# A change to a kernel

A Trainium2 kernel in Tile. Each change is traced through the code before it is run; then its result is given, and at the end why.

## The inputs

From the reference program:

~~~python
D_MODEL = 2048
BATCH = 1
SEQ = 256
DEPTH = 1
DEC_BATCH = 8
DEC_SEQ = 16
PAST_LEN = 512
CHUNK = 64
Q_BLOCK = 128
EPS = 1e-6
MLA_HEADS = 8
Q_LORA = 512
KV_LORA = 512
NOPE_DIM = 128
ROPE_DIM = 64
V_DIM = 128
ROPE_THETA = 10000.0
MLA_SCALE = (NOPE_DIM + ROPE_DIM) ** -0.5
GLA_HEADS = 4
GLA_DK = 128
GLA_DV = 256
GATE_RANK = 16
GATE_TAU = 16.0
MLA_WIDTH = MLA_HEADS * V_DIM
GLA_WIDTH = GLA_HEADS * GLA_DV
MIX_WIDTH = MLA_WIDTH + GLA_WIDTH
IN_SPLITS = (Q_LORA, KV_LORA, ROPE_DIM, GLA_HEADS * GLA_DK, GLA_HEADS * GLA_DK, GLA_WIDTH, GATE_RANK, GLA_WIDTH)
D_IN = Q_LORA + KV_LORA + ROPE_DIM + 2 * GLA_HEADS * GLA_DK + GLA_WIDTH + GATE_RANK + GLA_WIDTH
D_FF = -(-8 * D_MODEL // (3 * 256)) * 256
PLE_DIM = 256
kernel_name = "hybrid_mla_gla_streaming_step"
_drawn_inputs = setup_inputs
def setup_inputs(seed: int = 0) -> dict:
    key = jax.random.key(seed)
    ks = jax.random.split(key, 32)
    def nrm(k, shape, scale):
        return jax.random.normal(k, shape, jnp.float32) * scale
    def gain(k, n):
        return 1.0 + 0.05 * jax.random.normal(k, (DEPTH, n), jnp.float32)
    return {
        "x_prompt": nrm(ks[0], (BATCH, SEQ, D_MODEL), 1.0),
        "x_sample": nrm(ks[1], (DEC_BATCH, DEC_SEQ, D_MODEL), 1.0),
        "cache_ckv": nrm(ks[2], (DEPTH, DEC_BATCH, PAST_LEN, KV_LORA), 1.0),
        "cache_krope": nrm(ks[3], (DEPTH, DEC_BATCH, PAST_LEN, ROPE_DIM), 1.0),
        "state_gla": nrm(ks[4], (DEPTH, DEC_BATCH, GLA_HEADS, GLA_DK, GLA_DV), 2.0),
        "p_prompt": nrm(ks[5], (DEPTH, BATCH, SEQ, PLE_DIM), 1.0),
        "p_sample": nrm(ks[6], (DEPTH, DEC_BATCH, DEC_SEQ, PLE_DIM), 1.0),
        "g_pre_mix": gain(ks[7], D_MODEL),
        "w_in": nrm(ks[8], (DEPTH, D_MODEL, D_IN), D_MODEL ** -0.5),
        "g_q": gain(ks[9], Q_LORA),
        "w_uq": nrm(ks[10], (DEPTH, Q_LORA, MLA_HEADS * (NOPE_DIM + ROPE_DIM)), Q_LORA ** -0.5),
        "w_uk": nrm(ks[11], (DEPTH, KV_LORA, MLA_HEADS, NOPE_DIM), KV_LORA ** -0.5),
        "g_kv": gain(ks[12], KV_LORA),
        "w_ga": nrm(ks[13], (DEPTH, GATE_RANK, GLA_HEADS * GLA_DK), GATE_RANK ** -0.5),
        "b_ga": nrm(ks[14], (DEPTH, GLA_HEADS * GLA_DK), 0.1),
        "w_uv": nrm(ks[15], (DEPTH, KV_LORA, MLA_HEADS, V_DIM), KV_LORA ** -0.5),
        "g_gla": gain(ks[16], GLA_DV),
        "w_out": nrm(ks[17], (DEPTH, MIX_WIDTH, D_MODEL), MIX_WIDTH ** -0.5),
        "g_post_mix": gain(ks[18], D_MODEL),
        "g_pre_ffn": gain(ks[19], D_MODEL),
        "w_gate": nrm(ks[20], (DEPTH, D_MODEL, D_FF), D_MODEL ** -0.5),
        "w_up": nrm(ks[21], (DEPTH, D_MODEL, D_FF), D_MODEL ** -0.5),
        "w_down": nrm(ks[22], (DEPTH, D_FF, D_MODEL), D_FF ** -0.5),
        "g_post_ffn": gain(ks[23], D_MODEL),
        "w_ple": nrm(ks[24], (DEPTH, PLE_DIM, D_MODEL), PLE_DIM ** -0.5),
        "w_ple_gate": nrm(ks[25], (DEPTH, D_MODEL, D_MODEL), D_MODEL ** -0.5),
    }
def setup_inputs(seed=0):
    import zlib
    import numpy as np
    out = dict(_drawn_inputs(seed))
    spreads = {}
    factors = {'g_q': 6.184}
    for name, (base, spread) in spreads.items():
        noise = np.random.default_rng([zlib.crc32(name.encode()), seed]).standard_normal(out[name].shape)
        drawn = base * np.exp(spread * noise) if base else spread * noise
        out[name] = __import__('jax').numpy.asarray(drawn.astype(out[name].dtype))
    for name, factor in factors.items():
        out[name] = (out[name] * factor).astype(out[name].dtype)
    return out
~~~

## The kernel

This version passes the check below. Parts that the changes do not touch are left out, as marked.

~~~python
from contextlib import ExitStack
import numpy as np
import concourse.bass as bass
import concourse.tile as tile
from concourse import mybir
from concourse._compat import with_exitstack
F32 = mybir.dt.float32
F32R = mybir.dt.float32r
AF = mybir.ActivationFunctionType
ALU = mybir.AluOpType
AX = mybir.AxisListType
P = 128
DM = 2048
TP = 256
NB = 8
LB = 16
TS = NB * LB
T = TP + TS
NK = DM // P
PAST = 512
EPS = 1e-6
CKV = 512
NOPE = 128
ROPE = 64
NH = 8
GH = 4
DV = 256
FF = 5632
NFF = FF // P
FGROUPS = (8, 8, 8, 8, 8, 4)
SCALE = float((NOPE + ROPE) ** -0.5)
QG_SCALE = float(128 ** -0.5)
LEVELS = ((64, 32, 16, 8, 4, 2, 1), (64, 32, 16, 8, 4, 2, 1), (8, 4, 2, 1))
LV = (64, 32, 16, 8, 4, 2, 1)
C_ID, C_ONE, C_SW, C_UP, C_US = 0, 128, 256, 384, 512
C_LV = 640
C_SM = C_LV + 64 * len(LV)
C_COS = C_SM + 256
C_SIN = C_COS + T
C_DUP = C_SIN + T
C_DSW = C_DUP + 128
C_PAR = C_DSW + 128
NCST = C_PAR + 2
G_PRE, G_POST, G_FPRE, G_FPOST, G_Q, G_KV, G_GLA = 0, 16, 32, 48, 64, 68, 72
NG = 74
@with_exitstack
def layer(ctx: ExitStack, tc: tile.TileContext, I, O):
    nc = tc.nc
    pe, dve, act, pool, sp = nc.tensor, nc.vector, nc.scalar, nc.gpsimd, nc.sync
    const = ctx.enter_context(tc.tile_pool(name="const", bufs=1))
    stream = ctx.enter_context(tc.tile_pool(name="stream", bufs=3))
    acts = ctx.enter_context(tc.tile_pool(name="acts", bufs=1))
    psum = ctx.enter_context(tc.tile_pool(name="psum", bufs=8, space=bass.MemoryType.PSUM))
    def bank(name):
        return psum.tile([P, 512], F32, name=name, tag="b")
    def load(src, cols, parts=P):
        raw = stream.tile([P, 2048], F32, name="raw", tag="raw")
        sp.dma_start(out=raw[:parts, :cols], in_=src)
        return raw
    def split(raw, cols, step=1024):
        out = []
        for c in range(0, cols, step):
            n = min(step, cols - c)
            h = stream.tile([P, 1024], F32R, name="wh", tag="wh")
            l = stream.tile([P, 1024], F32R, name="wl", tag="wl")
            act.copy(out=h[:, :n], in_=raw[:, c:c + n])
            dve.tensor_tensor(out=l[:, :n], in0=raw[:, c:c + n], in1=h.bitcast(F32)[:, :n], op=ALU.subtract)
            out.append((h, l))
        return out
    def weights(src, cols=2048, step=1024):
        with tc.high_priority(offset=PRIO):
            return split(load(src, cols), cols, step)
    def mm3(out, w, a, start, stop):
        pe.matmul(out, lhsT=w[0], rhs=a[0], start=start, stop=False)
        pe.matmul(out, lhsT=w[0], rhs=a[1], start=False, stop=False)
        pe.matmul(out, lhsT=w[1], rhs=a[0], start=False, stop=stop)
    def at(hl, *idx):
        return hl[0][idx], hl[1][idx]
    def to_hl(hl, idx, src):
        h, l = at(hl, *idx)
        act.copy(out=h, in_=src)
        dve.tensor_tensor(out=l, in0=src, in1=h.bitcast(F32), op=ALU.subtract)
    PRIO = 3000
    gains = const.tile([P, NG], F32, name="gains")
    sp.dma_start(out=gains, in_=I["gains"])
    cst = const.tile([P, NCST], F32, name="cst")
    epst = const.tile([P, 3], F32, name="epst")
# ... lines 88 to 90 left out
    ident = cst[:, C_ID:C_ID + P]
    ones = cst[:, C_ONE:C_ONE + P]
    def g(col, n=0):
        return gains[:, col + n:col + n + 1]
    def rstd(out, total, n, logscale=False):
        act.activation(out=out, in_=total, func=AF.Ln, scale=1.0 / n, bias=epst[:, 0:1])
        if logscale:
            act.activation(out=out, in_=out, func=AF.Exp, scale=-0.5, bias=epst[:, 2:3])
        else:
            act.activation(out=out, in_=out, func=AF.Exp, scale=-0.5)
    def col_sums(src, width, name):
        ps = bank(name)
        pe.matmul(ps[:, :width], lhsT=ones, rhs=src, start=True, stop=True)
        return ps[:, :width]
    def act_pair(name):
        h = acts.tile([P, NK, T], F32R, name=name + "h", tag="ah")
        l = acts.tile([P, NK, T], F32R, name=name + "l", tag="al")
        return h, l
    def gemm(out, subs, a, nk, m=P, per=8):
        for k in range(nk):
            w = subs[k // per]
            c = (k % per) * m
            mm3(out, at(w, slice(None), slice(c, c + m)), at(a, slice(None), k), k == 0, k == nk - 1)
    def gemm_group(srcs, a, name):
        banks = [bank(f"{name}{n}") for n in range(4)]
        for c in range(4):
# ... lines 117 to 121 left out
            for k, n in order:
                w = subs[k // per]
                col = (k % per) * 512 + n * P
                kk = 4 * c + k
                mm3(banks[n][:, :T], at(w, slice(None), slice(col, col + P)), at(a, slice(None), kk),
                    kk == 0, kk == NK - 1)
        return [b[:, :T] for b in banks]
    mla_stack = ExitStack()
    mla = mla_stack.enter_context(tc.tile_pool(name="mla", bufs=1))
    gla_stack = ExitStack()
    gla = gla_stack.enter_context(tc.tile_pool(name="gla", bufs=1))
    def tmp(pl, shape=(P, 512), bufs=6):
        return pl.tile(list(shape), F32, name="tmp", tag="tmp", bufs=bufs)
    a = act_pair("a")
    rx = mla.tile([P, T], F32, name="rx")
    ssx = mla.tile([P, T], F32, name="ssx")
    for c in range(4):
        with tc.high_priority(offset=PRIO):
            xr = load(I["xT"][:, 4 * c:4 * c + 4, :], 4 * T)
        for j in range(4):
            k = 4 * c + j
            xk = xr[:, j * T:(j + 1) * T]
            act.activation(out=a[0][:, k], in_=xk, func=AF.Copy, scale=g(G_PRE, k))
            dve.scalar_tensor_tensor(out=a[1][:, k], in0=xk, scalar=g(G_PRE, k), in1=a[0][:, k].bitcast(F32),
                                     op0=ALU.mult, op1=ALU.subtract)
            if k == 0:
                act.activation(out=ssx, in_=xk, func=AF.Square)
            else:
                sq = tmp(gla)
                act.activation(out=sq[:, :T], in_=xk, func=AF.Square)
                pool.tensor_tensor(out=ssx, in0=ssx, in1=sq[:, :T], op=ALU.add)
        if c == 0:
            sp.dma_start(out=cst, in_=I["cst"])
    rstd(rx, col_sums(ssx, T, "sx"), DM)
    win = iter(range(29))
    def win_tile(name, m=P):
        if m == P:
            subs = weights(I["win"][next(win)])
            ps = bank(name)
            gemm(ps[:, :T], subs, a, NK)
        else:
            subs = weights(I["wmisc"], NK * m, 8 * m)
            ps = bank(name)
            gemm(ps[:m, :T], subs, a, NK, m=m)
        return ps
    qg = gla.tile([P, 3, GH, P], F32, name="qg")
    kg = gla.tile([P, 3, GH, P], F32, name="kg")
    rx3 = rx.rearrange("p (c t) -> p c t", c=3)
    for h, ps in enumerate(gemm_group(I["wqg"], a, "qg")):
        dve.scalar_tensor_tensor(out=qg[:, :, h, :], in0=ps.rearrange("p (c t) -> p c t", c=3), scalar=QG_SCALE,
                                 in1=rx3, op0=ALU.mult, op1=ALU.mult)
    wga = mla.tile([P, 512], F32, name="wga")
    sp.dma_start(out=wga[64:81], in_=I["wga"])
    misc = win_tile("misc", 80)
    kr = mla.tile([64, T], F32, name="kr")
    dve.tensor_tensor(out=kr, in0=misc[0:64, :T], in1=rx[0:64], op=ALU.mult)
    glr = mla.tile([P, T], F32, name="glr")
    dve.memset(glr[64:96], 1.0)
    dve.tensor_tensor(out=glr[64:80], in0=misc[64:80, :T], in1=rx[64:80], op=ALU.mult)
    for h in range(GH):
        ps = win_tile("kg")
        dve.tensor_tensor(out=kg[:, :, h, :], in0=ps[:, :T].rearrange("p (c t) -> p c t", c=3), in1=rx3, op=ALU.mult)
    bc = gla.tile([P, 3, GH, P], F32, name="bc")
    for c in range(3):
        pz = bank("pz")
        pe.matmul(pz, lhsT=glr[64:81, c * P:(c + 1) * P], rhs=wga[64:81], start=True, stop=True)
        e = tmp(gla)
        act.activation(out=e, in_=pz, func=AF.Abs)
        act.activation(out=e, in_=e, func=AF.Exp, scale=-1.0)
        act.activation(out=e, in_=e, func=AF.Ln, bias=epst[:, 1:2])
        la = tmp(gla)
        dve.scalar_tensor_tensor(out=la, in0=pz, scalar=0.0, in1=e, op0=ALU.min, op1=ALU.subtract)
        pb = bank("pb")
        u = cst[:, C_UP:C_UP + P] if c < 2 else cst[:, C_US:C_US + P]
        for h in range(GH):
            pe.matmul(pb[:, h * P:(h + 1) * P], lhsT=la[:, h * P:(h + 1) * P], rhs=u, start=True, stop=True)
        act.copy(out=bc[:, c].rearrange("p h t -> p (h t)"), in_=pb)
    at_ = []
    for c in range(3):
        q2, k2, b2 = (x[:, c].rearrange("p h t -> p (h t)") for x in (qg, kg, bc))
        att = gla.tile([P, GH, P], F32, name="att", tag="att", bufs=3)
        pd = bank("pd")
        for h in range(GH):
            pe.matmul(pd[:, h * P:(h + 1) * P], lhsT=kg[:, c, h, :], rhs=qg[:, c, h, :], start=True, stop=True)
        dve.tensor_tensor(out=att, in0=pd.rearrange("p (h t) -> p h t", h=GH),
                          in1=ident.unsqueeze(1).broadcast_to([P, GH, P]), op=ALU.mult)
        for m in LEVELS[c]:
            nb = 512 // (2 * m)
            d = tmp(gla)
            d3 = d.rearrange("p (x s) -> p x s", s=2 * m)
            b3 = b2.rearrange("p (x s) -> p x s", s=2 * m)
            dve.tensor_tensor(out=d3, in0=b3, in1=b3[:, :, m - 1:m].broadcast_to([P, nb, 2 * m]), op=ALU.subtract)
            act.activation(out=d3[:, :, :m], in_=d3[:, :, :m], func=AF.Exp, scale=-1.0)
            act.activation(out=d3[:, :, m:], in_=d3[:, :, m:], func=AF.Exp)
            ke = tmp(gla)
            dve.tensor_tensor(out=ke, in0=k2, in1=d, op=ALU.mult)
            qe = tmp(gla)
            dve.tensor_tensor(out=qe[:, :256].rearrange("p (x s) -> p x s", s=m),
                              in0=q2.rearrange("p (x s) -> p x s", s=2 * m)[:, :, m:], in1=d3[:, :, m:], op=ALU.mult)
            pl = bank("pl")
            for h in range(GH):
                pe.matmul(pl[:, h * 64:(h + 1) * 64], lhsT=ke[:, h * P:(h + 1) * P], rhs=qe[:, h * 64:(h + 1) * 64],
                          start=True, stop=True)
            lm = cst[:, C_LV + 64 * LV.index(m):C_LV + 64 * LV.index(m) + 64]
            mk = tmp(gla)
            dve.tensor_tensor(out=mk[:, :256].rearrange("p (h t) -> p h t", h=GH),
                              in0=pl[:, :256].rearrange("p (h t) -> p h t", h=GH),
                              in1=lm.unsqueeze(1).broadcast_to([P, GH, 64]), op=ALU.mult)
            a3 = att.rearrange("p h (x s) -> p (h x) s", s=2 * m)[:, :, m:]
            dve.tensor_tensor(out=a3, in0=a3, in1=mk[:, :256].rearrange("p (x s) -> p x s", s=m), op=ALU.add)
        at_.append(att)
    vt = gla.tile([P, 3, GH * DV], F32, name="vt")
    for j in range(8):
        ps = win_tile("v")
        zv = tmp(gla)
        dve.tensor_tensor(out=zv[:, :T], in0=ps[:, :T], in1=rx, op=ALU.mult)
        pt = bank("pt")
        for c in range(3):
            pe.transpose(out=pt[:, c * P:(c + 1) * P], in_=zv[:, c * P:(c + 1) * P], identity=ident)
        act.copy(out=vt[:, :, j * P:(j + 1) * P], in_=pt[:, :T].rearrange("p (c v) -> p c v", c=3))
    def norm4(name, gcol, logscale):
        z = mla.tile([P, 4, T], F32, name=name)
        ss = mla.tile([P, T], F32, name=name + "s", tag="ss", bufs=2)
        for n in range(4):
            ps = win_tile(name)
            dve.tensor_tensor(out=z[:, n], in0=ps[:, :T], in1=rx, op=ALU.mult)
            if n == 0:
                act.activation(out=ss, in_=z[:, n], func=AF.Square)
            else:
                sq = tmp(gla)
                act.activation(out=sq[:, :T], in_=z[:, n], func=AF.Square)
                dve.tensor_tensor(out=ss, in0=ss, in1=sq[:, :T], op=ALU.add)
        rstd(ss, col_sums(ss, T, name + "p"), 512, logscale)
        for n in range(4):
            dve.scalar_tensor_tensor(out=z[:, n], in0=z[:, n], scalar=g(gcol, n), in1=ss, op0=ALU.mult, op1=ALU.mult)
        return z
    ckv = norm4("ckv", G_KV, False)
    sp.dma_start(out=O["ckvT"].rearrange("(n p) t -> p n t", p=P), in_=ckv)
    cqn = norm4("cq", G_Q, True)
    cos, sin = cst[:, C_COS:C_COS + T], cst[:, C_SIN:C_SIN + T]
    krd = mla.tile([P, T], F32, name="krd")
    pdup, psw = bank("pdup"), bank("psw")
    pe.matmul(pdup[:, :T], lhsT=cst[0:64, C_DUP:C_DUP + P], rhs=kr, start=True, stop=True)
    pe.matmul(psw[:, :T], lhsT=cst[0:64, C_DSW:C_DSW + P], rhs=kr, start=True, stop=True)
    kt2 = tmp(gla)
    dve.tensor_tensor(out=krd, in0=pdup[:, :T], in1=cos, op=ALU.mult)
    dve.tensor_tensor(out=kt2[:, :T], in0=psw[:, :T], in1=sin, op=ALU.mult)
    dve.tensor_tensor(out=krd, in0=krd, in1=kt2[:, :T], op=ALU.add)
    sp.dma_start(out=O["krT"], in_=krd[0:64])
    og = gla.tile([P, GH, 2, T], F32, name="og")
    s1 = gla.tile([P, GH, DV], F32, name="s1")
    def decayed_keys(c, last):
        d = tmp(gla)
        d3 = d.rearrange("p (x s) -> p x s", s=last)
        b3 = bc[:, c].rearrange("p h t -> p (h t)").rearrange("p (x s) -> p x s", s=last)
        dve.tensor_tensor(out=d3, in0=b3[:, :, last - 1:last].broadcast_to([P, 512 // last, last]), in1=b3,
                          op=ALU.subtract)
        act.activation(out=d, in_=d, func=AF.Exp)
        dve.tensor_tensor(out=d, in0=d, in1=kg[:, c].rearrange("p h t -> p (h t)"), op=ALU.mult)
        pk = bank("pk")
        for h in range(GH):
            pe.transpose(out=pk[:, h * P:(h + 1) * P], in_=d[:, h * P:(h + 1) * P], identity=ident)
        return pk
    def scaled_queries(c):
        qe = gla.tile([P, GH, P], F32, name="qeb", tag="qeb", bufs=1)
        act.activation(out=qe, in_=bc[:, c], func=AF.Exp)
        dve.tensor_tensor(out=qe, in0=qe, in1=qg[:, c], op=ALU.mult)
        return qe
    def outputs(c, po):
        sl = slice(c * P, (c + 1) * P)
        sq = tmp(gla)
        s3 = sq.rearrange("p (h t) -> p h t", h=GH)
        s4 = tmp(gla)
        for i in range(2):
            o4 = po[i].rearrange("p (h v t) -> p h v t", h=2, v=2)
            oi = og[:, 2 * i:2 * i + 2, :, sl]
            act.copy(out=oi, in_=o4)
            act.activation(out=s4, in_=po[i], func=AF.Square)
            q4 = s4.rearrange("p (h v t) -> p h v t", h=2, v=2)
            dve.tensor_tensor(out=s3[:, 2 * i:2 * i + 2], in0=q4[:, :, 0], in1=q4[:, :, 1], op=ALU.add)
        ro = tmp(gla)
        rstd(ro, col_sums(sq, 512, "so"), DV)
        r3 = ro.rearrange("p (h t) -> p h t", h=GH)
        for v in range(2):
            dve.scalar_tensor_tensor(out=og[:, :, v, sl], in0=og[:, :, v, sl], scalar=g(G_GLA, v), in1=r3,
                                     op0=ALU.mult, op1=ALU.mult)
    for c in range(2):
        if c == 1:
            qe = scaled_queries(1)
        po = []
        for i in range(2):
            pb = bank("po")
            for j in range(4):
                h, v = 2 * i + j // 2, j % 2
                o = pb[:, j * P:(j + 1) * P]
                col = h * DV + v * P
                pe.matmul(o, lhsT=vt[:, c, col:col + P], rhs=at_[c][:, h, :], start=True, stop=c == 0)
                if c == 1:
                    pe.matmul(o, lhsT=s1[:, h, v * P:(v + 1) * P], rhs=qe[:, h, :], start=False, stop=True)
            po.append(pb)
        outputs(c, po)
        pk = decayed_keys(c, P)
        kd = tmp(gla)
        act.copy(out=kd, in_=pk)
        for i in range(2):
            pst = bank("pst")
            for h in (2 * i, 2 * i + 1):
                pe.matmul(pst[:, (h % 2) * DV:(h % 2 + 1) * DV], lhsT=kd[:, h * P:(h + 1) * P],
                          rhs=vt[:, c, h * DV:(h + 1) * DV], start=True, stop=True)
            if c == 0:
                act.copy(out=s1[:, 2 * i:2 * i + 2], in_=pst.rearrange("p (h v) -> p h v", h=2))
            else:
                if i == 0:
                    eb = gla.tile([P, GH], F32, name="eb")
                    act.activation(out=eb, in_=bc[:, 1, :, P - 1], func=AF.Exp)
                for h in (2 * i, 2 * i + 1):
                    dve.scalar_tensor_tensor(out=s1[:, h], in0=s1[:, h], scalar=eb[:, h:h + 1],
                                             in1=pst[:, (h % 2) * DV:(h % 2 + 1) * DV], op0=ALU.mult, op1=ALU.add)
    sp.dma_start(out=O["gla_p"].rearrange("h d v -> d h v"), in_=s1)
    qe = scaled_queries(2)
    pk = decayed_keys(2, LB)
    kde, kdo = tmp(gla), tmp(gla)
    act.activation(out=kde, in_=pk, func=AF.Copy, scale=cst[:, C_PAR:C_PAR + 1])
    act.activation(out=kdo, in_=pk, func=AF.Copy, scale=cst[:, C_PAR + 1:C_PAR + 2])
    ebs = gla.tile([P, GH, NB], F32, name="ebs")
    act.activation(out=ebs, in_=bc[:, 2].rearrange("p h (b t) -> p h b t", t=LB)[:, :, :, LB - 1], func=AF.Exp)
    po = []
    for i in range(2):
        pb = bank("po")
        po.append(pb)
        for h in (2 * i, 2 * i + 1):
            s0 = gla.tile([P, NB, DV], F32, name="s0")
            sp.dma_start(out=s0, in_=I["state"][:, h].rearrange("b d v -> d b v"))
            for v in range(2):
                j = 2 * (h % 2) + v
                o = pb[:, j * P:(j + 1) * P]
                col = h * DV + v * P
                pe.matmul(o, lhsT=vt[:, 2, col:col + P], rhs=at_[2][:, h, :], start=True, stop=False)
                for b in range(NB):
                    pe.matmul(o[:, b * LB:(b + 1) * LB], lhsT=s0[:, b, v * P:(v + 1) * P],
                              rhs=qe[:, h, b * LB:(b + 1) * LB], start=False, stop=b == NB - 1)
            for b2 in range(NB // 2):
                pst = bank("pst")
                rows = slice(32 * b2, 32 * b2 + 32)
                for e in range(2):
                    kd = (kde, kdo)[e]
                    pe.matmul(pst[:, e * DV:(e + 1) * DV], lhsT=kd[rows, h * P:(h + 1) * P],
                              rhs=vt[rows, 2, h * DV:(h + 1) * DV], start=True, stop=True)
                for e in range(2):
                    b = 2 * b2 + e
                    dve.scalar_tensor_tensor(out=s0[:, b], in0=s0[:, b], scalar=ebs[:, h, b:b + 1],
                                             in1=pst[:, e * DV:(e + 1) * DV], op0=ALU.mult, op1=ALU.add)
            sp.dma_start(out=O["gla_s"][:, h].rearrange("b d v -> d b v"), in_=s0)
    outputs(2, po)
    for j in range(8):
        ps = win_tile("r")
        z = tmp(gla)
        dve.tensor_tensor(out=z[:, :T], in0=ps[:, :T], in1=rx, op=ALU.mult)
        act.activation(out=z[:, :T], in_=z[:, :T], func=AF.Silu)
        oj = og[:, j // 2, j % 2]
        dve.tensor_tensor(out=oj, in0=oj, in1=z[:, :T], op=ALU.mult)
    mix = act_pair("mix")
    for j in range(8):
        to_hl(mix, (slice(None), 8 + j), og[:, j // 2, j % 2])
    gla_stack.close()
    at_stack = ExitStack()
    att = at_stack.enter_context(tc.tile_pool(name="attn", bufs=1, reuse_waits="tile"))
    ap_stack = ExitStack()
    att_p = ap_stack.enter_context(tc.tile_pool(name="attp", bufs=1, reuse_waits="tile"))
    cqh = att_p.tile([P, 4, T], F32R, name="cqh")
    cql = att_p.tile([P, 4, T], F32R, name="cql")
    ckh = att_p.tile([P, 4, TP], F32R, name="ckh")
    ckl = att_p.tile([P, 4, TP], F32R, name="ckl")
    for n in range(4):
        to_hl((cqh, cql), (slice(None), n), cqn[:, n])
    for n in range(4):
        to_hl((ckh, ckl), (slice(None), n), ckv[:, n, :TP])
    pt = bank("pt")
    for n in range(4):
        pe.transpose(out=pt[:, n * P:(n + 1) * P], in_=ckv[:, n, TP:], identity=ident)
    ckn = att.tile([P, CKV], F32, name="ckn")
    act.copy(out=ckn, in_=pt)
    qn = att_p.tile([P, NH, TP], F32, name="qn")
    qns = att.tile([P, NH, TS], F32, name="qns")
    qrp = att_p.tile([P, NH, TP], F32, name="qrp")
    pool.memset(qrp, 0.0)
    qrs = att.tile([P, NB, NH, LB], F32, name="qrs")
    dve.memset(qrs, 0.0)
    for cch in range(3):
        for s, w in enumerate(weights(I["wuq"][cch])):
            for n in range(2):
                nt = 4 * cch + 2 * s + n
                ps = bank("uq")
                for k in range(4):
                    col = (4 * n + k) * P
                    mm3(ps[:, :T], at(w, slice(None), slice(col, col + P)), (cqh[:, k], cql[:, k]), k == 0, k == 3)
                if nt < NH:
                    act.copy(out=qn[:, nt], in_=ps[:, :TP])
                    act.copy(out=qns[:, nt], in_=ps[:, TP:T])
                    continue
                j = nt - NH
                qr = tmp(att_p, (P, T), 3)
                act.copy(out=qr[:, :T], in_=ps[:, :T])
                psw = bank("psw")
                pe.matmul(psw[:, :T], lhsT=cst[:, C_SW:C_SW + P], rhs=qr[:, :T], start=True, stop=True)
                q2 = tmp(att_p, (P, T), 3)
                dve.tensor_tensor(out=q2[:, :T], in0=psw[:, :T], in1=sin, op=ALU.mult)
                q1 = tmp(att_p, (P, T), 3)
                dve.tensor_tensor(out=q1[:, :T], in0=qr[:, :T], in1=cos, op=ALU.mult)
                for e in range(2):
                    rows = slice(64 * e, 64 * e + 64)
                    dve.tensor_tensor(out=qrp[rows, 2 * j + e], in0=q1[rows, :TP], in1=q2[rows, :TP], op=ALU.add)
                    dve.tensor_tensor(out=qrs[rows, :, 2 * j + e, :],
                                      in0=q1[rows, TP:T].rearrange("p (b t) -> p b t", t=LB),
                                      in1=q2[rows, TP:T].rearrange("p (b t) -> p b t", t=LB), op=ALU.add)
    smask = cst[:, C_SM:C_SM + 256]
    for hp in range(4):
# ... lines 439 to 442 left out
        kn = att_p.tile([P, 2, TP], F32, name="kn", tag="kn", bufs=2)
# ... lines 444 to 450 left out
        vp = att_p.tile([P, 2, 2 * P], F32, name="vp", tag="vp", bufs=2)
# ... lines 452 to 460 left out
        dve.tensor_copy(out=vp, in_=pv.rearrange("p (c d) -> p c d", c=2))
        pa, pb = bank("pa"), bank("pb")
        for n in range(2):
            h = 2 * hp + n
            oa, ob = pa[:, n * P:(n + 1) * P], pb[:, n * TP:(n + 1) * TP]
            pe.matmul(oa, lhsT=qn[:, h, :P], rhs=kn[:, n, :P], start=True, stop=False)
            pe.matmul(oa, lhsT=qrp[:, h, :P], rhs=krd[:, :P], start=False, stop=True)
            pe.matmul(ob, lhsT=qn[:, h, P:TP], rhs=kn[:, n, :], start=True, stop=False)
            pe.matmul(ob, lhsT=qrp[:, h, P:TP], rhs=krd[:, :TP], start=False, stop=True)
        s = att_p.tile([P, 2, 3 * P], F32, name="s", tag="s", bufs=2)
        views = ((s[:, :, :P], pa[:, :256].rearrange("p (n t) -> p n t", n=2), smask[:, P:], P),
                 (s[:, :, P:], pb.rearrange("p (n t) -> p n t", n=2), smask, TP))
        st = att_p.tile([P, 2, 2, 2], F32, name="st", tag="st", bufs=2)
        for i, (sv, pv_, mv, n) in enumerate(views):
            dve.tensor_tensor(out=sv, in0=pv_, in1=mv.unsqueeze(1).broadcast_to([P, 2, n]), op=ALU.add)
            dve.tensor_reduce(out=st[:, 0, i], in_=sv, op=ALU.max, axis=AX.X)
            dve.tensor_tensor(out=sv, in0=sv, in1=st[:, 0, i].unsqueeze(2).broadcast_to([P, 2, n]), op=ALU.subtract)
        act.activation(out=s, in_=s, func=AF.Exp)
        for i, (sv, _, _, n) in enumerate(views):
            dve.tensor_reduce(out=st[:, 1, i], in_=sv, op=ALU.add, axis=AX.X)
        dve.reciprocal(out=st[:, 1], in_=st[:, 1])
        for i, (sv, _, _, n) in enumerate(views):
            dve.tensor_tensor(out=sv, in0=sv, in1=st[:, 1, i].unsqueeze(2).broadcast_to([P, 2, n]), op=ALU.mult)
        pT = att_p.tile([P, 2, 3, P], F32, name="pT", tag="pT", bufs=2)
        for n in range(2):
            ptr = bank("ptr")
            for j in range(3):
                pe.transpose(out=ptr[:, j * P:(j + 1) * P], in_=s[:, n, j * P:(j + 1) * P], identity=ident)
            act.copy(out=pT[:, n], in_=ptr[:, :3 * P].rearrange("p (j q) -> p j q", j=3))
        po = bank("po")
        for n in range(2):
            vn = slice(n * P, (n + 1) * P)
            o = po[:, n * TP:n * TP + P]
            pe.matmul(o, lhsT=vp[:, 0, vn], rhs=pT[:, n, 0], start=True, stop=True)
            o = po[:, n * TP + P:(n + 1) * TP]
            pe.matmul(o, lhsT=vp[:, 0, vn], rhs=pT[:, n, 1], start=True, stop=False)
            pe.matmul(o, lhsT=vp[:, 1, vn], rhs=pT[:, n, 2], start=False, stop=True)
        to_hl(mix, (slice(None), slice(2 * hp, 2 * hp + 2), slice(0, TP)), po.rearrange("p (n t) -> p n t", n=2))
    ap_stack.close()
    ap_stack = ExitStack()
    att_p = ap_stack.enter_context(tc.tile_pool(name="atts", bufs=1, reuse_waits="tile"))
    ql = att_p.tile([P, 4, NB, NH, LB], F32, name="ql")
    for cch in range(2):
        with tc.high_priority(offset=PRIO):
            w = load(I["wukT"][cch], 2048)
        for n in range(4):
            h = 4 * cch + n
            ps = bank("pql")
            for j in range(4):
                pe.matmul(ps[:, j * P:(j + 1) * P], lhsT=w[:, (4 * n + j) * P:(4 * n + j + 1) * P], rhs=qns[:, h],
                          start=True, stop=True)
            for j in range(4):
                (act.copy if j % 2 else dve.tensor_copy)(
                    out=ql[:, j, :, h, :], in_=ps[:, j * P:(j + 1) * P].rearrange("p (b t) -> p b t", b=NB))
    ol = att_p.tile([P, 4, NH, NB, LB], F32, name="ol")
    NKEY = PAST + LB
    HK = NKEY // 2
    for b in range(NB):
        keys = att_p.tile([P, 5, NKEY], F32, name="keys", tag="keys", bufs=2)
# ... lines 520 to 524 left out
        vals = stream.tile([P, 4, CKV], F32, name="raw", tag="raw")
# ... lines 526 to 534 left out
        st = att_p.tile([P, 8], F32, name="st2", tag="st2", bufs=2)
        dve.tensor_reduce(out=st[:, 0:1], in_=sc[0][:, :HK], op=ALU.max, axis=AX.X)
        dve.tensor_reduce(out=st[:, 1:2], in_=sc[1][:, :HK], op=ALU.max, axis=AX.X)
        dve.tensor_reduce(out=st[:, 2:3], in_=st[:, 0:2], op=ALU.max, axis=AX.X, negate=True)
        p = att_p.tile([P, 5 * P], F32, name="p", tag="p", bufs=2)
        dve.memset(p[:, PAST:], 0.0)
        for n, (dst, src) in enumerate(((p[:, :HK], sc[0][:, :HK]), (p[:, HK:PAST], sc[1][:, :PAST - HK]),
                                        (p[:, PAST + b * LB:PAST + (b + 1) * LB], sc[1][:, PAST - HK:HK]))):
            act.activation(out=dst, in_=src, func=AF.Exp, bias=st[:, 2:3], accum_out=st[:, 3 + n:4 + n])
        dve.tensor_reduce(out=st[:, 6:7], in_=st[:, 3:6], op=ALU.add, axis=AX.X)
        dve.reciprocal(out=st[:, 6:7], in_=st[:, 6:7])
        dve.tensor_scalar(out=p, in0=p, scalar1=st[:, 6:7], scalar2=None, op0=ALU.mult)
        ptr, ptn = bank("ptr"), bank("ptn")
        for j in range(4):
            pe.transpose(out=ptr[:, j * P:(j + 1) * P], in_=p[:, j * P:(j + 1) * P], identity=ident)
        pe.transpose(out=ptn[:, :P], in_=p[:, PAST:], identity=ident)
        pT = att_p.tile([P, 5, P], F32, name="pT2", tag="pT2", bufs=2)
        dve.tensor_copy(out=pT[:, 0:4], in_=ptr.rearrange("p (j q) -> p j q", j=4))
        act.copy(out=pT[:, 4], in_=ptn[:, :P])
        po = bank("pol")
        for j in range(4):
            o = po[:, j * P:(j + 1) * P]
            for k in range(4):
                pe.matmul(o, lhsT=vals[:, k, j * P:(j + 1) * P], rhs=pT[:, k], start=k == 0, stop=False)
            pe.matmul(o, lhsT=ckn[:, j * P:(j + 1) * P], rhs=pT[:, 4], start=False, stop=True)
        for j in range(4):
            (act.copy if j % 2 else dve.tensor_copy)(
                out=ol[:, j, :, b, :], in_=po[:, j * P:(j + 1) * P].rearrange("p (h t) -> p h t", h=NH))
    for cch in range(2):
        with tc.high_priority(offset=PRIO):
            w = load(I["wuv"][cch], 2048)
        ps = bank("puv")
# ... lines 567 to 574 left out
    ffn = ctx.enter_context(tc.tile_pool(name="ffn", bufs=1, reuse_waits="tile"))
    hh = ffn.tile([P, NK, T], F32, name="hh")
    sp.dma_start(out=hh, in_=I["xT"])
    acc = ffn.tile([P, NK, T], F32, name="acc")
    def sq_add(ss, src, first):
        if first:
            act.activation(out=ss, in_=src, func=AF.Square)
        else:
            q = tmp(ffn, (P, T), 6)
            act.activation(out=q, in_=src, func=AF.Square)
            dve.tensor_tensor(out=ss, in0=ss, in1=q, op=ALU.add)
    sm = ffn.tile([P, T], F32, name="sm", tag="sm", bufs=2)
    for n in range(NK):
        ps = bank("mix")[:, :T]
        gemm(ps, weights(I["wout"][n]), mix, NK)
        dve.tensor_copy(out=acc[:, n], in_=ps)
        sq_add(sm, acc[:, n], n == 0)
    def residual(ss, gcol):
        rstd(ss, col_sums(ss, T, "sr"), DM)
        for n in range(NK):
            t = tmp(ffn, (P, T), 6)
            dve.scalar_tensor_tensor(out=t, in0=acc[:, n], scalar=g(gcol, n), in1=ss, op0=ALU.mult, op1=ALU.mult)
            dve.tensor_tensor(out=hh[:, n], in0=hh[:, n], in1=t, op=ALU.add)
            yield n
    f = act_pair("f")
    sf = ffn.tile([P, T], F32, name="sf", tag="sm", bufs=2)
    for n in residual(sm, G_POST):
# ... lines 602 to 606 left out
        else:
            q = tmp(ffn, (P, T), 6)
            act.activation(out=q, in_=hh[:, n], func=AF.Square)
            pool.tensor_tensor(out=sf, in0=sf, in1=q, op=ALU.add)
    rf = ffn.tile([P, T], F32, name="rf")
    first = gemm_group(I["wgu0"], f, "gu")
    rstd(rf, col_sums(sf, T, "sfp"), DM)
    def gated(pg, pu):
        z = tmp(ffn, (P, T), 6)
        dve.tensor_tensor(out=z, in0=pg, in1=rf, op=ALU.mult)
        act.activation(out=z, in_=z, func=AF.Silu)
        y = tmp(ffn, (P, T), 6)
        dve.tensor_tensor(out=y, in0=pu, in1=rf, op=ALU.mult)
        dve.tensor_tensor(out=z, in0=z, in1=y, op=ALU.mult)
        h = ffn.tile([P, T], F32R, name="sh", tag="sh", bufs=10)
        l = ffn.tile([P, T], F32R, name="sl", tag="sl", bufs=10)
        act.copy(out=h, in_=z)
        dve.tensor_tensor(out=l, in0=z, in1=h.bitcast(F32), op=ALU.subtract)
        return h, l
    def gate_up(j):
        if j < 2:
            return gated(first[j], first[2 + j])
        ps = []
        for i in range(2):
            pb = bank("gu")[:, :T]
            gemm(pb, weights(I["wgu"][2 * (j - 2) + i]), f, NK)
            ps.append(pb)
        return gated(*ps)
    sd = ffn.tile([P, T], F32, name="sd", tag="sm", bufs=2)
    todo = list(range(NFF))
# ... lines 637 to 658 left out
    ph = ffn.tile([P, 2, T], F32R, name="ph")
    pl = ffn.tile([P, 2, T], F32R, name="pl")
    pT = load(I["pT"], 2 * T)[:, :2 * T].rearrange("p (k t) -> p k t", k=2)
    for k in range(2):
        to_hl((ph, pl), (slice(None), k), pT[:, k])
    for n in residual(sd, G_FPOST):
        to_hl(h2, (slice(None), n), hh[:, n])
    emb = [ffn.tile([P, T], F32, name="emb", tag="sh" if n % 2 else "sl", bufs=10) for n in range(NK)]
    for c in range(2):
        for s, w in enumerate(weights(I["wple"][c])):
            for n in range(4):
                ps = bank("ple")[:, :T]
                for k in range(2):
                    col = (2 * n + k) * P
                    mm3(ps, at(w, slice(None), slice(col, col + P)), (ph[:, k], pl[:, k]), k == 0, k == 1)
                act.copy(out=emb[8 * c + 4 * s + n], in_=ps)
    first = gemm_group(I["wpg0"], h2, "pg")
    for n in range(NK):
        if n < 4:
            ps = first[n]
        else:
            ps = bank("pg")[:, :T]
            gemm(ps, weights(I["wpg"][n - 4]), h2, NK)
        z = tmp(ffn, (P, T), 6)
        act.activation(out=z, in_=ps, func=AF.Sigmoid)
        dve.tensor_tensor(out=z, in0=z, in1=emb[n], op=ALU.mult)
        dve.tensor_tensor(out=z, in0=z, in1=hh[:, n], op=ALU.add)
        sp.dma_start(out=O["yT"][n * P:(n + 1) * P, :], in_=z)
def _by_out(w):
    k, n = w.shape
    return np.ascontiguousarray(w.reshape(k // P, P, n // P, P).transpose(2, 1, 0, 3)).reshape(n // P, P, k)
def _by_k(w):
    return np.ascontiguousarray(w.reshape(4, 4, P, 512).transpose(0, 2, 1, 3)).reshape(4, P, 2048)
def _packed(w, per):
    t = _by_out(w)
    n, _, k = t.shape
    return np.ascontiguousarray(t.reshape(n // per, per, P, k).transpose(0, 2, 1, 3)).reshape(n // per, P, per * k)
def _constants():
    c = np.zeros((P, NCST), np.float32)
# ... lines 698 to 717 left out
    pos = np.concatenate([np.arange(TP), np.tile(PAST + np.arange(LB), NB)]).astype(np.float32)
# ... lines 719 to 724 left out
    c[:, C_PAR + 1] = (i // LB) % 2 == 1
    return c
def kernel(**inputs):
    import concourse.bacc as bacc
# ... lines 729 to 769 left out
    at = 0
# ... lines 771 to 775 left out
    feeds, I, O = {}, {}, {}
    for name, v in arrays.items():
        v = np.ascontiguousarray(v)
        feeds[f"in_{name}"] = v
        I[name] = nc.dram_tensor(f"in_{name}", v.shape, mybir.dt.from_np(v.dtype), kind="ExternalInput").ap()
    for name, shape in outs.items():
        O[name] = nc.dram_tensor(f"out_{name}", shape, F32, kind="ExternalOutput").ap()
# ... lines 783 to 785 left out
    y, c, k = (np.asarray(r[f"out_{n}"]).T for n in ("yT", "ckvT", "krT"))
    return (
        np.ascontiguousarray(y[:TP]).reshape(1, TP, DM),
        np.ascontiguousarray(y[TP:]).reshape(NB, LB, DM),
# ... lines 790 to 797 left out
~~~

## The check

Each version is built for the chip and then run in the instruction-level simulator with its race detector on. The run must end, and the outputs must be finite and agree with the reference within bounds. A version can fail by a data race, a semaphore race, a deadlock, NaN or inf, wrong values, a read of memory that it has not written, or a refusal by the build. The simulator fills memory that was never written with NaN and refuses most reads of bytes that still belong to an earlier tile. Tile gives a tile its slot at its first write; tiles of one tag take their slots in the order in which the code first writes them, while other ready work may be reordered; a deadlock over slots is found when the kernel is built.

## Change 1, to the kernel above

~~~diff
--- before.py
+++ after.py
@@ -50,9 +50,9 @@
     const = ctx.enter_context(tc.tile_pool(name="const", bufs=1))
     stream = ctx.enter_context(tc.tile_pool(name="stream", bufs=3))
     acts = ctx.enter_context(tc.tile_pool(name="acts", bufs=1))
-    psum = ctx.enter_context(tc.tile_pool(name="psum", bufs=8, space=bass.MemoryType.PSUM))
-    def bank(name):
-        return psum.tile([P, 512], F32, name=name, tag="b")
+    psum = ctx.enter_context(tc.tile_pool(name="psum", bufs=4, space=bass.MemoryType.PSUM))
+    def bank(name, tag="g"):
+        return psum.tile([P, 512], F32, name=name, tag=tag)
     def load(src, cols, parts=P):
         raw = stream.tile([P, 2048], F32, name="raw", tag="raw")
         sp.dma_start(out=raw[:parts, :cols], in_=src)
@@ -99,7 +99,7 @@
         else:
             act.activation(out=out, in_=out, func=AF.Exp, scale=-0.5)
     def col_sums(src, width, name):
-        ps = bank(name)
+        ps = bank(name, "s")
         pe.matmul(ps[:, :width], lhsT=ones, rhs=src, start=True, stop=True)
         return ps[:, :width]
     def act_pair(name):
@@ -132,6 +132,8 @@
     gla = gla_stack.enter_context(tc.tile_pool(name="gla", bufs=1))
     def tmp(pl, shape=(P, 512), bufs=6):
         return pl.tile(list(shape), F32, name="tmp", tag="tmp", bufs=bufs)
+    def ev():
+        return gla.tile([P, T], F32, name="ev", tag="ev", bufs=2)
     a = act_pair("a")
     rx = mla.tile([P, T], F32, name="rx")
     ssx = mla.tile([P, T], F32, name="ssx")
@@ -183,7 +185,7 @@
         dve.tensor_tensor(out=kg[:, :, h, :], in0=ps[:, :T].rearrange("p (c t) -> p c t", c=3), in1=rx3, op=ALU.mult)
     bc = gla.tile([P, 3, GH, P], F32, name="bc")
     for c in range(3):
-        pz = bank("pz")
+        pz = bank("pz", "s")
         pe.matmul(pz, lhsT=glr[64:81, c * P:(c + 1) * P], rhs=wga[64:81], start=True, stop=True)
         e = tmp(gla)
         act.activation(out=e, in_=pz, func=AF.Abs)
@@ -191,7 +193,7 @@
         act.activation(out=e, in_=e, func=AF.Ln, bias=epst[:, 1:2])
         la = tmp(gla)
         dve.scalar_tensor_tensor(out=la, in0=pz, scalar=0.0, in1=e, op0=ALU.min, op1=ALU.subtract)
-        pb = bank("pb")
+        pb = bank("pb", "s")
         u = cst[:, C_UP:C_UP + P] if c < 2 else cst[:, C_US:C_US + P]
         for h in range(GH):
             pe.matmul(pb[:, h * P:(h + 1) * P], lhsT=la[:, h * P:(h + 1) * P], rhs=u, start=True, stop=True)
@@ -200,7 +202,7 @@
     for c in range(3):
         q2, k2, b2 = (x[:, c].rearrange("p h t -> p (h t)") for x in (qg, kg, bc))
         att = gla.tile([P, GH, P], F32, name="att", tag="att", bufs=3)
-        pd = bank("pd")
+        pd = bank("pd", "s")
         for h in range(GH):
             pe.matmul(pd[:, h * P:(h + 1) * P], lhsT=kg[:, c, h, :], rhs=qg[:, c, h, :], start=True, stop=True)
         dve.tensor_tensor(out=att, in0=pd.rearrange("p (h t) -> p h t", h=GH),
@@ -218,7 +220,7 @@
             qe = tmp(gla)
             dve.tensor_tensor(out=qe[:, :256].rearrange("p (x s) -> p x s", s=m),
                               in0=q2.rearrange("p (x s) -> p x s", s=2 * m)[:, :, m:], in1=d3[:, :, m:], op=ALU.mult)
-            pl = bank("pl")
+            pl = bank("pl", "s")
             for h in range(GH):
                 pe.matmul(pl[:, h * 64:(h + 1) * 64], lhsT=ke[:, h * P:(h + 1) * P], rhs=qe[:, h * 64:(h + 1) * 64],
                           start=True, stop=True)
@@ -233,9 +235,9 @@
     vt = gla.tile([P, 3, GH * DV], F32, name="vt")
     for j in range(8):
         ps = win_tile("v")
-        zv = tmp(gla)
+        zv = ev()
         dve.tensor_tensor(out=zv[:, :T], in0=ps[:, :T], in1=rx, op=ALU.mult)
-        pt = bank("pt")
+        pt = bank("pt", "s")
         for c in range(3):
             pe.transpose(out=pt[:, c * P:(c + 1) * P], in_=zv[:, c * P:(c + 1) * P], identity=ident)
         act.copy(out=vt[:, :, j * P:(j + 1) * P], in_=pt[:, :T].rearrange("p (c v) -> p c v", c=3))
@@ -248,7 +250,7 @@
             if n == 0:
                 act.activation(out=ss, in_=z[:, n], func=AF.Square)
             else:
-                sq = tmp(gla)
+                sq = ev()
                 act.activation(out=sq[:, :T], in_=z[:, n], func=AF.Square)
                 dve.tensor_tensor(out=ss, in0=ss, in1=sq[:, :T], op=ALU.add)
         rstd(ss, col_sums(ss, T, name + "p"), 512, logscale)
@@ -260,7 +262,7 @@
     cqn = norm4("cq", G_Q, True)
     cos, sin = cst[:, C_COS:C_COS + T], cst[:, C_SIN:C_SIN + T]
     krd = mla.tile([P, T], F32, name="krd")
-    pdup, psw = bank("pdup"), bank("psw")
+    pdup, psw = bank("pdup", "s"), bank("psw", "s")
     pe.matmul(pdup[:, :T], lhsT=cst[0:64, C_DUP:C_DUP + P], rhs=kr, start=True, stop=True)
     pe.matmul(psw[:, :T], lhsT=cst[0:64, C_DSW:C_DSW + P], rhs=kr, start=True, stop=True)
     kt2 = tmp(gla)
@@ -278,7 +280,7 @@
                           op=ALU.subtract)
         act.activation(out=d, in_=d, func=AF.Exp)
         dve.tensor_tensor(out=d, in0=d, in1=kg[:, c].rearrange("p h t -> p (h t)"), op=ALU.mult)
-        pk = bank("pk")
+        pk = bank("pk", "s")
         for h in range(GH):
             pe.transpose(out=pk[:, h * P:(h + 1) * P], in_=d[:, h * P:(h + 1) * P], identity=ident)
         return pk
@@ -310,7 +312,7 @@
             qe = scaled_queries(1)
         po = []
         for i in range(2):
-            pb = bank("po")
+            pb = bank("po", "s")
             for j in range(4):
                 h, v = 2 * i + j // 2, j % 2
                 o = pb[:, j * P:(j + 1) * P]
@@ -324,7 +326,7 @@
         kd = tmp(gla)
         act.copy(out=kd, in_=pk)
         for i in range(2):
-            pst = bank("pst")
+            pst = bank("pst", "s")
             for h in (2 * i, 2 * i + 1):
                 pe.matmul(pst[:, (h % 2) * DV:(h % 2 + 1) * DV], lhsT=kd[:, h * P:(h + 1) * P],
                           rhs=vt[:, c, h * DV:(h + 1) * DV], start=True, stop=True)
@@ -347,7 +349,7 @@
     act.activation(out=ebs, in_=bc[:, 2].rearrange("p h (b t) -> p h b t", t=LB)[:, :, :, LB - 1], func=AF.Exp)
     po = []
     for i in range(2):
-        pb = bank("po")
+        pb = bank("po", "s")
         po.append(pb)
         for h in (2 * i, 2 * i + 1):
             s0 = gla.tile([P, NB, DV], F32, name="s0")
@@ -361,7 +363,7 @@
                     pe.matmul(o[:, b * LB:(b + 1) * LB], lhsT=s0[:, b, v * P:(v + 1) * P],
                               rhs=qe[:, h, b * LB:(b + 1) * LB], start=False, stop=b == NB - 1)
             for b2 in range(NB // 2):
-                pst = bank("pst")
+                pst = bank("pst", "s")
                 rows = slice(32 * b2, 32 * b2 + 32)
                 for e in range(2):
                     kd = (kde, kdo)[e]
@@ -375,7 +377,7 @@
     outputs(2, po)
     for j in range(8):
         ps = win_tile("r")
-        z = tmp(gla)
+        z = ev()
         dve.tensor_tensor(out=z[:, :T], in0=ps[:, :T], in1=rx, op=ALU.mult)
         act.activation(out=z[:, :T], in_=z[:, :T], func=AF.Silu)
         oj = og[:, j // 2, j % 2]
@@ -396,7 +398,7 @@
         to_hl((cqh, cql), (slice(None), n), cqn[:, n])
     for n in range(4):
         to_hl((ckh, ckl), (slice(None), n), ckv[:, n, :TP])
-    pt = bank("pt")
+    pt = bank("pt", "s")
     for n in range(4):
         pe.transpose(out=pt[:, n * P:(n + 1) * P], in_=ckv[:, n, TP:], identity=ident)
     ckn = att.tile([P, CKV], F32, name="ckn")
@@ -422,7 +424,7 @@
                 j = nt - NH
                 qr = tmp(att_p, (P, T), 3)
                 act.copy(out=qr[:, :T], in_=ps[:, :T])
-                psw = bank("psw")
+                psw = bank("psw", "s")
                 pe.matmul(psw[:, :T], lhsT=cst[:, C_SW:C_SW + P], rhs=qr[:, :T], start=True, stop=True)
                 q2 = tmp(att_p, (P, T), 3)
                 dve.tensor_tensor(out=q2[:, :T], in0=psw[:, :T], in1=sin, op=ALU.mult)
@@ -483,11 +485,11 @@
             dve.tensor_tensor(out=sv, in0=sv, in1=st[:, 1, i].unsqueeze(2).broadcast_to([P, 2, n]), op=ALU.mult)
         pT = att_p.tile([P, 2, 3, P], F32, name="pT", tag="pT", bufs=2)
         for n in range(2):
-            ptr = bank("ptr")
+            ptr = bank("ptr", "s")
             for j in range(3):
                 pe.transpose(out=ptr[:, j * P:(j + 1) * P], in_=s[:, n, j * P:(j + 1) * P], identity=ident)
             act.copy(out=pT[:, n], in_=ptr[:, :3 * P].rearrange("p (j q) -> p j q", j=3))
-        po = bank("po")
+        po = bank("po", "s")
         for n in range(2):
             vn = slice(n * P, (n + 1) * P)
             o = po[:, n * TP:n * TP + P]
@@ -505,7 +507,7 @@
             w = load(I["wukT"][cch], 2048)
         for n in range(4):
             h = 4 * cch + n
-            ps = bank("pql")
+            ps = bank("pql", "s")
             for j in range(4):
                 pe.matmul(ps[:, j * P:(j + 1) * P], lhsT=w[:, (4 * n + j) * P:(4 * n + j + 1) * P], rhs=qns[:, h],
                           start=True, stop=True)
@@ -544,14 +546,14 @@
         dve.tensor_reduce(out=st[:, 6:7], in_=st[:, 3:6], op=ALU.add, axis=AX.X)
         dve.reciprocal(out=st[:, 6:7], in_=st[:, 6:7])
         dve.tensor_scalar(out=p, in0=p, scalar1=st[:, 6:7], scalar2=None, op0=ALU.mult)
-        ptr, ptn = bank("ptr"), bank("ptn")
+        ptr, ptn = bank("ptr", "s"), bank("ptn", "s")
         for j in range(4):
             pe.transpose(out=ptr[:, j * P:(j + 1) * P], in_=p[:, j * P:(j + 1) * P], identity=ident)
         pe.transpose(out=ptn[:, :P], in_=p[:, PAST:], identity=ident)
         pT = att_p.tile([P, 5, P], F32, name="pT2", tag="pT2", bufs=2)
         dve.tensor_copy(out=pT[:, 0:4], in_=ptr.rearrange("p (j q) -> p j q", j=4))
         act.copy(out=pT[:, 4], in_=ptn[:, :P])
-        po = bank("pol")
+        po = bank("pol", "s")
         for j in range(4):
             o = po[:, j * P:(j + 1) * P]
             for k in range(4):
~~~

### Trace

1. The diff, in order.
- Pool `psum`: `bufs=8` becomes `bufs=4`. `bank` gains a `tag` argument, so tag "b" becomes "g" (default) or "s".
- `col_sums` goes to "s".
- New `ev()`: a `gla` tile [128, 384] F32, tag "ev", `bufs=2`.
- `pz`, `pb`, `pd`, `pl` go to "s".
- V loop: `zv` moves to `ev()`, `pt` to "s". `norm4`: `sq` moves to `ev()`.
- `pdup`, `psw`, `pk`, prompt `po`, `pst`, sample `po` and sample `pst` go to "s". R loop: `z` moves to `ev()`.
- Attention: `pt`, `psw`, `ptr`, `po`, `pql`, `ptr`/`ptn`, `pol` go to "s". `misc`, `kg`, `v`, `uq`, `pa`, `pb`, `mix`, `gu`, `ple`, `pg`, `puv` stay on "g".

2. PSUM space. Each tile is [P, 512] F32 = 2048 B, one bank. Two tags of 4 slots make 8 banks, and the Trainium skill's PSUM page gives 8 banks per partition. No third tag is printed; the default covers every left-out `bank(...)` call. The total fits exactly.

3. SBUF space. Growth is 2 * 384 * 4 = 3072 B while `gla` is open, so the total is formed, with small tiles rounded up to 32 B.
- `const`: NCST = 640 + 448 + 256 + 384 + 384 + 128 + 128 + 2 = 2370 words = 9480, rounded to 9504; `gains` 296 to 320; `epst` 32. Sum 9856.
- `stream`: raw 3 * 8192, wh 3 * 4096, wl 3 * 4096 = 49152.
- `acts`: 2 * 16 * 384 * 4 = 49152.
- `mla`: `rx`, `ssx`, `kr`, `glr`, `krd` 7680; `wga` 2048; `ckv` and `cq` 12288; `ss` 3072. Sum 25088.
- `gla`: `qg`, `kg`, `bc`, `att` 24576; `vt` 12288; `og` 12288; `s1` 4096; `qeb` 2048; `s0` 8192; `tmp` 12288; `eb` 32; `ebs` 128; `ev` 3072. Sum 79008.
- Total 9856 + 49152 + 49152 + 25088 + 79008 = 212256 B.
The skill's SBUF page gives 224 − 16 = about 208 KiB usable. The sum lies about 600 B below. The margin is thin, but it holds. `mix = act_pair("mix")` reuses tags "ah" and "al" and adds nothing.

4. The later phases do not grow: `ev` belongs to `gla`, which `gla_stack.close()` ends before `attn` opens. Is `ev()` called after that? Its callers are the V loop, `norm4("ckv")`, `norm4("cq")` and the R loop, all earlier.

5. Contents of `ev`. `zv[:, :T]` is the whole tile, written by the multiply with `rx` before three transposes read columns 0:384. `sq[:, :T]` is written by Square before the add. `z[:, :T]` is written by the multiply, then Silu in place, then read. Every byte read was written under that name. The multiply reads one PSUM operand and one SBUF operand, which is legal on VectorE, and the transposes read SBUF.

6. Which cycle over slots could exist? Each tag hands out slots in code order of first writes, so it suffices that plain program order never needs more live tiles than slots: the earliest unfinished instruction then finds only earlier tiles holding its tag. Remaining steps count live tiles.

7. Tag "g", start. `gemm_group(I["wqg"])` makes four banks: 4 of 4. The four `qg` multiplies read them with `rx3`, and `rx` comes from `col_sums(ssx...)`, now on "s" and earlier in code. So no "g" bank is needed to free the four. `misc` is the fifth and waits for one release; it then serves `kr` and `glr`. Each `kg` and each `v` bank is live one at a time.

8. Tag "s", gates. For c = 0, `pz` is live until `la`, then `pb` until `act.copy` into `bc`: at most 2. `pd` is read once. Each level takes one `pl`; 7 + 7 + 4 = 18 levels rotate through 4 slots, each freed by the `mk` multiply. `pdup` and `psw` are 2.

9. Prompt GLA, c = 1. `po` i = 0 and i = 1 hold 2. Inside `outputs` they are copied and squared, then `so` is written: at most 3. `pk` ends at the copy to `kd`, and each `pst` ends at its copy or its two `scalar_tensor_tensor` reads. So at most 3 of 4 are live.

10. Sample GLA, the riskiest place. `po` 0 is held over h = 0 and h = 1. `s0` has one buffer, so the load for h = 1 waits for h = 0's output DMA, hence for all four `pst` of h = 0. Order on "s": po0, pst, pst, pst, pst (h = 0), four more (h = 1), po1. Can the fourth `pst` be forced onto po0's slot? A strictly cyclic assignment would do that: pst 4 would wait for po0, po0 for s0 of h = 1, and that for pst 4. However, slots are taken from a pool of free slots at first write, not by index. The first `pst` frees its slot after the two updates `in1=pst[:, e * DV:(e + 1) * DV]`, which need only `s0` and `ebs`. So po0 holds one slot and the psts go through the other three.

11. The last trips of that loop: po0 and po1 are held (2), and h = 3's psts use the remaining 2 slots one at a time. Then `outputs(2, po)` reads both and `so` follows. The peak in program order is 3.

12. Do the tmp tiles couple with "s"? `kde` and `kdo` stay live through the loop, 2 of 6; `outputs` adds `sq`, `s4`, `ro`, at most 5. Moving `zv`, `sq` and `z` to `ev` only lowers demand. On "ev" one tile is live at a time in program order, with 2 slots.

13. Attention. `uq` ("g") is read before the next one; `psw` ("s") is 1. Per head pair `pa` and `pb` are 2 on "g", beside `pv`, which ends at the copy to `vp`. `ptr` and `po` are single on "s". The banks written in lines 439 to 460 are partly left out. Decode: the two `sc` banks (their allocation left out) live until the three Exps; `ptr`, `ptn` are 2 and `pol` follows their copies: at most 3 on "s". `pql` is 1.

14. FFN. `first = gemm_group(I["wgu0"], f, "gu")` fills all four "g" slots. `gated` needs `rf` from `col_sums(sf, ...)`, which is on "s" and so is not behind the four. `gate_up(0)` frees banks 0 and 2, `gate_up(1)` banks 1 and 3. Later `gate_up` calls hold 2. The down-projection loop (lines 637 to 658) is left out. `wpg0`: the `ple` banks are copied to `emb` before; n = 0..3 free one each, and n = 4 asks for one afterwards.

15. Accumulation. Does the tag split put two open groups in one bank? Each tile still owns a bank, and inside `pb`, `pst` and `pol` the groups run one after another, as `start`/`stop` show. In the sample `po`, slice j finishes its 8 b matmuls before slice j+1 starts and clears the bits. Clearing leaves finished data alone. Engine conflicts on a reused bank are ordered by the release wait on the tile.

16. Weighing. No printed line needs more than 4 live tiles in "g" or "s", or 2 in "ev". SBUF comes to 212256 B of about 208 KiB. The riskiest change is `po` held in "s" across eight `pst` with a single `s0`, closed by the `scalar_tensor_tensor` reads that free each `pst` into the free pool. The remaining risks are the thin SBUF margin and the left-out down-projection lines. The forecast is a pass.

Verdict before the run: it passes the check (chance of passing: 87 in 100).

### Result

The version passed the check.

## Why change 1 passed

A near version deadlocked:

~~~text
DeadlockException: Deadlock detected!
Tile raw_6020 (needed by I-6021, InstDMACopy from kernel.py::58) is waiting for a slot of tag 'raw' (without tag= or offset=, a tile's tag is its name) of pool 'stream' (bufs=3); all of that tag's slots are held by raw_5823, raw_5892, raw_5951.
Tile sfp_5738 (needed by I-5739, InstMatmult from kernel.py::103) is waiting for a slot of tag 'g' of pool 'psum' (bufs=4); all of that tag's slots are held by gu0_5494, gu1_5495, gu2_5496, gu3_5497.
[cut]
~~~

From that version to this one:

~~~diff
--- before.py
+++ after.py
@@ -100,5 +100,5 @@
             act.activation(out=out, in_=out, func=AF.Exp, scale=-0.5)
     def col_sums(src, width, name):
-        ps = bank(name)
+        ps = bank(name, "s")
         pe.matmul(ps[:, :width], lhsT=ones, rhs=src, start=True, stop=True)
         return ps[:, :width]
~~~

The tightest place is the start of the FFN. `first = gemm_group(I["wgu0"], f, "gu")` fills four PSUM tiles of tag "g", and with `bufs=4` that is every slot of the tag. They are freed only by the multiplies in `gated`, `in0=pg, in1=rf` and `in0=pu, in1=rf`. `rf` is written by `rstd(rf, col_sums(sf, T, "sfp"), DM)`, which comes after the four.

In this version `col_sums` says `bank(name, "s")`, so `sfp` takes a slot that no `gu` tile holds. `rf` is written, `gate_up(0)` frees banks 0 and 2, and `gate_up(1)` frees 1 and 3.

The near version has `bank(name)` there. Its message shows the cycle: `sfp_5738` waits for tag "g", held by `gu0_5494` to `gu3_5497`, whose readers need `rf`, which needs `sfp`. The `raw_6020` wait is likely a consequence, weights for stalled gemms. The kernel before the change kept `col_sums` on the same tag as `gu`, but with `bufs=8` a fifth slot was free.

The rule, that a tag's slot is released only after all its readers, comes from the message and Tile's stated behaviour. Eight banks in two tags of 4 fit the PSUM size that the Trainium skill's PSUM page gives.

On a chip. No chip run of this version is shown, and a pass in the simulator leaves that open.

The trace in hindsight. The forecast was right. Step 14 decided it: `rf` comes from `col_sums(sf, ...)`, "which is on "s" and so is not behind the four". Step 7 tested the same pattern for `wqg`, where `rx` is written first. Steps 10 and 16 understate how long the first sample `po` is held: only `outputs(2, po)` reads it, after both trips, so it stays live over all four heads and sixteen `pst` tiles, not two heads and eight. The peak of 3 is unchanged. The recount gives 212256 B of about 208 KiB, about 600 B spare, 18 levels, and at most 3 live banks of "s" at the sample `po`. Step 16 ranked the sample `po` as riskiest; the near version's run shows `sfp` was the place that breaks. Steps 13 and 14 rested partly on left-out lines (head-pair banks, the `sc` banks, the down projection). The pass settles those doubts and the thin SBUF margin for the build and the simulator.

To carry over. When one PSUM tag is split into smaller ones, find each group of tiles that fills its tag and check that whatever its releasing readers need, such as a column sum issued after the group, takes its slot from another tag or was written earlier.
